# A change to a kernel

A Trainium2 kernel in Tile for eight cores. Each change is traced through the code before it is run; then its result is given, and at the end why.

## The inputs

From the reference program:

~~~python
D_MODEL = 1024
BATCH = 1
SEQ = 256
DEPTH = 1
CTX_LEN = 256
GRID_W = 64
N_MOD = 6
EPS = 1e-6
A_HEADS = 8
A_HEAD_DIM = 128
A_WIDTH = A_HEADS * A_HEAD_DIM
A_CHUNK = 64
B_GROUPS = 8
B_GROUP_DIM = 128
B_WIDTH = B_GROUPS * B_GROUP_DIM
B_CHUNK = 128
B_ROWS_PER_CHUNK = B_CHUNK // GRID_W
N_EXPERTS = 32
TOP_K = 4
D_EXPERT = 1024
SWIGLU_LIMIT = 7.0
SWIGLU_ALPHA = 1.702
MOE_BLOCK = 256
SPLITS = (A_WIDTH, A_WIDTH, A_WIDTH, A_WIDTH, A_WIDTH, B_WIDTH, B_WIDTH, D_MODEL, D_MODEL)
IN_WIDTH = 5 * A_WIDTH + 2 * B_WIDTH + 2 * D_MODEL
kernel_name = "hybrid_hgrn2_chunkmlp_moe_dit_block"
_drawn_inputs = setup_float32
def setup_float32(seed: int = 0) -> dict:
    key = jax.random.key(0)
    ks = jax.random.split(key, 24)
    nrm = lambda k, shape, s: s * jax.random.normal(k, shape, jnp.float32)
    L, E, F = DEPTH, N_EXPERTS, D_EXPERT
    return {
        'x': nrm(ks[0], (BATCH, SEQ, D_MODEL), 1.0),
        'c': nrm(ks[1], (BATCH, D_MODEL), 1.0),
        'ctx': nrm(ks[2], (BATCH, CTX_LEN, D_MODEL), 1.0),
        'c_ctx': nrm(ks[3], (D_MODEL,), 1.0),
        'norm1_g': 1.0 + nrm(ks[4], (L, D_MODEL), 0.02),
        'norm2_g': 1.0 + nrm(ks[5], (L, D_MODEL), 0.02),
        'w_mod': nrm(ks[6], (L, D_MODEL, N_MOD * D_MODEL), 0.5 * D_MODEL ** -0.5),
        'b_mod': nrm(ks[7], (L, N_MOD * D_MODEL), 0.02),
        'w_in': nrm(ks[8], (L, D_MODEL, IN_WIDTH), D_MODEL ** -0.5),
        'lb_fwd': nrm(ks[9], (L + 1, A_WIDTH), 0.1),
        'lb_bwd': nrm(ks[10], (L + 1, A_WIDTH), 0.1),
        'gnorm_g': 1.0 + nrm(ks[11], (L, A_HEAD_DIM), 0.02),
        'w_s': nrm(ks[12], (L, B_GROUPS, B_CHUNK, B_CHUNK), B_CHUNK ** -0.5),
        'b_s': nrm(ks[13], (L, B_GROUPS, B_CHUNK), 0.02),
        'w_branch_a': nrm(ks[14], (L, A_WIDTH, D_MODEL), A_WIDTH ** -0.5),
        'w_branch_b': nrm(ks[15], (L, B_WIDTH, D_MODEL), B_WIDTH ** -0.5),
        'w_out': nrm(ks[16], (L, D_MODEL, D_MODEL), D_MODEL ** -0.5),
        'w_router': nrm(ks[17], (L, D_MODEL, E), D_MODEL ** -0.5),
        'b_router': nrm(ks[18], (L, E), 0.01),
        'w1': nrm(ks[19], (L, E, D_MODEL, 2 * F), D_MODEL ** -0.5),
        'b1': nrm(ks[20], (L, E, 2 * F), 0.02),
        'w2': nrm(ks[21], (L, E, F, D_MODEL), F ** -0.5),
        'b2': nrm(ks[22], (L, E, D_MODEL), 0.02),
        'final_g': 1.0 + nrm(ks[23], (D_MODEL,), 0.02),
    }
def setup_float32(seed=0):
    import zlib
    import numpy as np
    out = dict(_drawn_inputs(seed))
    spreads = {}
    factors = {'ctx': 8.0,
     'c_ctx': 8.0,
     'norm1_g': 7.722,
     'norm2_g': 15.235,
     'lb_fwd': 8.0,
     'lb_bwd': 8.0,
     'gnorm_g': 8.0,
     'b_s': 8.0,
     'b_router': 38.012,
     'b1': 30.936,
     'b2': 64.0,
     'final_g': 8.121}
    for name, (base, spread) in spreads.items():
        noise = np.random.default_rng([zlib.crc32(name.encode()), seed]).standard_normal(out[name].shape)
        drawn = base * np.exp(spread * noise) if base else spread * noise
        out[name] = __import__('jax').numpy.asarray(drawn.astype(out[name].dtype))
    for name, factor in factors.items():
        out[name] = (out[name] * factor).astype(out[name].dtype)
    return out
def setup_inputs():
    return {k: jnp.asarray(v).astype(jnp.bfloat16) for k, v in setup_float32(0).items()}
~~~

## The kernel

This version passes the check below. Parts that the changes do not touch are left out, as marked.

~~~python
from concourse import mybir
import concourse.bass as bass
from concourse.kernels.custom_comms.mesh import (
    tile_mesh_einops_device,
)
BF = mybir.dt.bfloat16
F32 = mybir.dt.float32
I32 = mybir.dt.int32
U32 = mybir.dt.uint32
A = mybir.ActivationFunctionType
OP = mybir.AluOpType
AX = mybir.AxisListType
GROUPS = [list(range(8))]
C8 = ("core_a", "core_b", "hbm")
EPS = 1e-6
CAP = 64
DED = 12
NB = (7, 2, 3)
def input_shard_spec():
    return {
        "w_mod": (None, None, C8),
        "b_mod": (None, C8),
# ... lines 23 to 35 left out
def kernel(tc, ins, outs):
    nc = tc.nc
    V, S, T, G, SY = nc.vector, nc.scalar, nc.tensor, nc.gpsimd, nc.sync
    out = outs[0]
    SYNC = mybir.DependencyInfo(mybir.DependencyClass.Sync, mybir.DependencyReason.DATA)
    def gather(dst, src, pat, stream=None):
        tile_mesh_einops_device(tc, dst, src, repeat=pat, replica_groups=GROUPS, stream=stream)
    def rsq(dst, src, eps):
        G.tensor_scalar(dst, src, eps, None, OP.add)
        return G.tensor_tensor(dst, dst, negh[:, 0:dst.shape[1]], OP.pow)
    pid_v = nc.vector.partition_id()
    pid_sp = nc.sync.partition_id()
    with tc.sbuf_pool(name="const", bufs=1) as cp, tc.sbuf_pool(name="wt", bufs=DED) as wp, tc.sbuf_pool(name="early", bufs=1) as pe:
        xg = cp.tile([128, 8, 194], F32, name="xg")
        with tc.sbuf_pool(name="ph1", bufs=1) as p1, tc.psum_pool(name="ps1", bufs=7) as pp1:
            def bank(dt=F32, shape=(128, 512), name="bk"):
                return pp1.tile(list(shape), dt, name=name, tag="bk")
            xt = pe.tile([128, 4, 1024], BF, name="xt", tag="E2")
            SY.dma_start(out=xt[:, 0:2], in_=ins["x"][0].rearrange("(t p) d -> p t d", p=128))
            rows = p1.tile([16, 128], BF, name="rows")
# ... lines 56 to 58 left out
            wm = pe.tile([128, 8, 768], BF, name="wm", tag="E1")
# ... lines 60 to 62 left out
            bm = p1.tile([6, 128], BF, name="bm")
            rowb = p1.tile([21, 128], BF, name="rowb")
# ... lines 65 to 67 left out
            wr = p1.tile([128, 32], BF, name="wr")
            SY.dma_start(out=wr[:], in_=ins["w_router"][0])
            wi = pe.tile([128, 9, 8, 128], BF, name="wi", tag="E4")
            winv = ins["w_in"][0].rearrange("(k p) (s h c) -> p k s h c", p=128, s=9, h=8)
            ORDER = [6, 5, 2, 3, 0, 1, 4, 7, 8]
# ... lines 73 to 76 left out
            ws = p1.tile([128, 128], BF, name="ws")
            late += [SY.dma_start(out=ws[:], in_=ins["w_s"][0, 0])]
            bsr = p1.tile([1, 128], BF, name="bsr")
            late += [SY.dma_start(out=bsr[:], in_=ins["b_s"][0])]
            wbb = p1.tile([128, 8, 128], BF, name="wbb")
            late += [SY.dma_start(out=wbb[:], in_=ins["w_branch_b"][0].rearrange("(k p) c -> p k c", p=128))]
            wba = p1.tile([128, 8, 128], BF, name="wba")
            late += [SY.dma_start(out=wba[:], in_=ins["w_branch_a"][0].rearrange("(k p) c -> p k c", p=128))]
            xs = p1.tile([128, 2, 128], BF, name="xs")
            late += [SY.dma_start(out=xs[:], in_=ins["x"][0].rearrange("(t p) (h c) -> p t h c", p=128, h=8)[:, :, bass.ds(pid_sp, 1), :].rearrange("p t o c -> p t (o c)"))]
            wo = p1.tile([128, 8, 128], BF, name="wo")
            late += [SY.dma_start(out=wo[:], in_=ins["w_out"][0].rearrange("(k p) c -> p k c", p=128))]
            brt = cp.tile([128, 32], BF, name="brt")
            late += [SY.dma_start(out=brt[:], in_=ins["b_router"][:, :].broadcast_to([128, 32]))]
            b1t = cp.tile([4, 2048], BF, name="b1t")
            late += [SY.dma_start(out=b1t[:], in_=ins["b1"][0])]
            b2t = cp.tile([4, 1024], BF, name="b2t")
            late += [SY.dma_start(out=b2t[:], in_=ins["b2"][0])]
            fgr = cp.tile([128, 256], BF, name="fgr")
            late += [SY.dma_start(out=fgr[:], in_=ins["final_g"].rearrange("(q n) -> q n", q=4).unsqueeze(0).broadcast_to([32, 4, 256]))]
            pieces = {}
            def after(dma, *prods):
                for p in prods:
                    tc.add_manual_dep(dma.ins, p.ins.name, SYNC, reason="exchange first")
            def load(n, tile=None, prods=()):
                e, j = n // 12, n % 12
                if tile is None:
                    tile = wp.tile([128, 2048], BF, name="wt", tag="wt")[:]
                if j < 8:
                    i = SY.dma_start(out=tile, in_=ins["w1"][0, e].rearrange("(k p) f -> p k f", p=128)[:, j])
                else:
                    m = j - 8
                    i = SY.dma_start(out=tile.rearrange("p (a f) -> p a f", a=8), in_=ins["w2"][0, e].rearrange("(k p) f -> p k f", p=128)[:, :, 256 * m:256 * m + 256])
                after(i, *prods)
                pieces[e, j] = tile
            nxt = 0
            idb = cp.tile([128, 128], BF, name="idb")
            V.memset(idb[:], 1.0)
            G.affine_select(out=idb[:], in_=idb[:], pattern=[[-1, 128]], compare_op=OP.is_equal, fill=0.0, base=0, channel_multiplier=1)
            idf = p1.tile([128, 128], F32, name="idf")
            V.memset(idf[:], 1.0)
            G.affine_select(out=idf[:], in_=idf[:], pattern=[[-1, 128]], compare_op=OP.is_equal, fill=0.0, base=0, channel_multiplier=1)
            onesb = cp.tile([128, 128], BF, name="onesb")
            V.memset(onesb[:], 1.0)
            onesm = cp.tile([128, 128], BF, name="onesm")
            V.memset(onesm[:], 1.0 / 128)
            negh = cp.tile([128, 2], F32, name="negh")
            V.memset(negh[:], -0.5)
            epst = cp.tile([128, 1], F32, name="epst")
            V.memset(epst[:], EPS)
            onesf = cp.tile([128, 128], F32, name="onesf")
            V.memset(onesf[:], 1.0)
            sel6 = p1.tile([6, 6, 2, 2], BF, name="sel6")
# ... lines 130 to 132 left out
            mF = p1.tile([128, 64], I32, name="mF")
            mB = p1.tile([128, 64], I32, name="mB")
# ... lines 135 to 139 left out
            with tc.manual_schedule(engines={mybir.EngineType.Activation, mybir.EngineType.PE, mybir.EngineType.DVE}):
                S.preload_act_table_set("sigmoid_and_others")
                S.dma_start(out=bm[:], in_=ins["b_mod"][0].rearrange("(k p) -> k p", p=128))
                S.dma_start(out=rowb[0:8, :], in_=ins["norm1_g"][0].rearrange("(k p) -> k p", p=128))
                S.dma_start(out=rowb[8:16, :], in_=ins["norm2_g"][0].rearrange("(k p) -> k p", p=128))
                pr = bank(BF, (128, 16), "pr")
                T.transpose(pr[:], rows[:], idb[0:16, 0:16])
                ssq = p1.tile([128, 4], F32, name="ssq")
                rs1 = p1.tile([128, 4], F32, name="rs1")
                junk = p1.tile([128, 1024], BF, name="junk", tag="T4")
                junk2 = p1.tile([128, 1024], BF, name="junk2", tag="DE")
                xn = pe.tile([128, 4, 1024], F32, name="xn", tag="E3")
                nrm = []
                def norm(h):
                    S.activation(junk[:], xt[:, 2 * h], A.Square, scale=1.0 / 32, accum_out=ssq[:, 2 * h:2 * h + 1])
                    V.tensor_tensor_reduce(junk2[:], xt[:, 2 * h + 1], xt[:, 2 * h + 1], 1.0 / 1024, 0.0, OP.mult, OP.add, ssq[:, 2 * h + 1:2 * h + 2])
                    nrm.append(rsq(rs1[:, 2 * h:2 * h + 2], ssq[:, 2 * h:2 * h + 2], EPS))
                    for t in (2 * h, 2 * h + 1):
                        V.tensor_scalar(xn[:, t], xt[:, t], rs1[:, t:t + 1], None, OP.mult)
                ccol = p1.tile([128, 16], F32, name="ccol")
                csg = p1.tile([128, 16], F32, name="csg")
                sc = p1.tile([128, 2, 2, 8], BF, name="sc")
# ... lines 162 to 167 left out
                norm(1)
                def later(inst):
                    after(inst, nrm[1])
                triu = cp.tile([128, 128], BF, name="triu")
                V.memset(triu[:], 1.0)
                later(G.affine_select(out=triu[:], in_=triu[:], pattern=[[1, 128]], compare_op=OP.is_ge, fill=0.0, base=0, channel_multiplier=-1))
                sel4 = cp.tile([4, 4, CAP], BF, name="sel4")
                V.memset(sel4[:], 1.0)
                later(G.affine_select(out=sel4[:], in_=sel4[:], pattern=[[-1, 4], [0, CAP]], compare_op=OP.is_equal, fill=0.0, base=0, channel_multiplier=1))
                iot = cp.tile([128, CAP], F32, name="iot")
                later(G.iota(out=iot[:], pattern=[[1, CAP]], base=1, channel_multiplier=0, allow_small_or_imprecise_dtypes=True))
                ioe = cp.tile([128, 32], F32, name="ioe")
                later(G.iota(out=ioe[:], pattern=[[1, 32]], base=0, channel_multiplier=0, allow_small_or_imprecise_dtypes=True))
                bq = cp.tile([128, 128], F32, name="bq")
# ... lines 182 to 184 left out
                SC = p1.tile([128, 2, 256], BF, name="SC")
                V.memset(SC[:], 0.0)
                kh = p1.tile([128, 2, 256], BF, name="kh")
                V.memset(kh[:], 0.0)
                Xc = p1.tile([128, 2, 2, 257], F32, name="Xc")
                V.memset(Xc[:, :, :, 0:1], 0.0)
                iop = cp.tile([128, 16], F32, name="iop")
                later(G.iota(out=iop[:], pattern=[[-1, 16]], base=0, channel_multiplier=1, allow_small_or_imprecise_dtypes=True))
                mk8 = cp.tile([128, 8, 128], BF, name="mk8")
                V.memset(mk8[:], 0.0)
                pt = {}
                def turn(k, ts):
                    if k not in pt:
                        pt[k] = bank(F32, (128, 512), "pt")
                    for t in ts:
                        T.transpose(pt[k][:, 128 * t:128 * t + 128], xn[:, t, 128 * k:128 * k + 128], idf[:])
# ... lines 201 to 203 left out
                for k in range(8):
                    for j in range(6):
                        T.matmul(pm[:, j], wm[:, k, 128 * j:128 * j + 128], sc[:, :, :, k], start=(k == 0 and j == 0), stop=False, skip_group_check=True)
                T.matmul(pm[:], bm[:], sel6[:], start=False, stop=True, skip_group_check=True)
                msg1 = p1.tile([128, 12], F32, name="msg1")
                m1 = V.tensor_reduce(msg1[:].rearrange("p (j c) -> p j c", c=2), pm[:].rearrange("p j h c -> p j c h"), AX.X, OP.add)
                for i in wil[1:]:
                    after(i, m1)
                modg = cp.tile([128, 8, 12], F32, name="modg")
                gather(modg[:], msg1[:], "R p f -> S p R f", stream="m")
                for k in range(5):
                    turn(k, (2, 3))
                prb = bank(BF, (128, 21), "prb")
                T.transpose(prb[:], rowb[:], idb[0:21, 0:21])
                cols = cp.tile([128, 21], F32, name="cols")
                V.tensor_copy(cols[:], prb[:])
                dl = p1.tile([128, 2], F32, name="dl")
                V.tensor_tensor(dl[:], cols[:, 16:20:2], cols[:, 17:20:2], OP.subtract)
                lb = p1.tile([128, 2], F32, name="lb")
                olb = p1.tile([128, 2], F32, name="olb")
                nolb = p1.tile([128, 2], F32, name="nolb")
# ... lines 225 to 228 left out
                A1 = p1.tile([128, 2, 8], F32, name="A1")
                for c in range(2):
                    V.scalar_tensor_tensor(A1[:, c], mod[:, 8:16, c], 1.0, cols[:, 0:8], OP.add, OP.mult)
                A2 = cp.tile([128, 8], F32, name="A2")
                own = p1.tile([128, 3], F32, name="own")
                hT = pe.tile([128, 8, 512], BF, name="hT", tag="E2")
                def zA(s, n, ps=None):
                    ps = bank(F32, (128, n), "z")[:] if ps is None else ps
                    for k in range(8):
                        T.matmul(ps, wi[:, s, k], hT[:, k, 0:n], start=(k == 0), stop=(k == 7), skip_group_check=True)
                    return ps
                for k in range(8):
# ... lines 241 to 246 left out
                for k in range(8):
                    for t in range(2):
                        T.matmul(pv[:, t], hT[:, k, 128 * t:128 * t + 128], wi[:, 6, k], start=(k == 0 and t == 0), stop=(k == 7), skip_group_check=True)
                    T.matmul(pu_[:], wi[:, 5, k], hT[:, k, 0:256], start=(k == 0), stop=(k == 7), skip_group_check=True)
                er = p1.tile([128, 256], F32, name="er", tag="Ta")
                S.activation(er[:], pv[:].rearrange("p t c -> p (t c)"), A.Erf, scale=0.7071067811865476)
                eu = p1.tile([128, 256], F32, name="eu", tag="Tc")
                S.activation(eu[:], pu_[:], A.Erf, scale=0.7071067811865476)
                vg = p1.tile([128, 2, 128], F32, name="vg")
                V.scalar_tensor_tensor(vg[:].rearrange("p t c -> p (t c)"), er[:], 1.0, pv[:].rearrange("p t c -> p (t c)"), OP.add, OP.mult)
                msg2 = p1.tile([128, 12], F32, name="msg2")
# ... lines 258 to 264 left out
                stg = p1.tile([128, 8, 12], F32, name="stg")
                gather(stg[:], msg2[:], "R p f -> S p R f", stream="s")
                ug = p1.tile([128, 256], F32, name="ug")
                V.scalar_tensor_tensor(ug[:], eu[:], 1.0, pu_[:], OP.add, OP.mult)
# ... lines 269 to 272 left out
                wrs = p1.tile([128, 32], F32, name="wrs")
                V.tensor_scalar(wrs[:], wr[:], own[:, 1:2], None, OP.mult)
                wrf = p1.tile([128, 32], F32, name="wrf")
                V.tensor_copy(wrf[:], wr[:])
                s2b = p1.tile([128, 128], F32, name="s2b")
                V.tensor_scalar(s2b[:], onesf[:], own[:, 2:3], None, OP.mult)
                sg = p1.tile([128, 2, 512], F32, name="sg", tag="T4")
                kl = p1.tile([128, 2, 2, 512], F32, name="kl", tag="KL")
                kk, lf = kl[:, 0], kl[:, 1]
                for d in range(2):
                    S.activation(sg[:, d], zA(2 + d, 512), A.Sigmoid)
                S.preload_act_table_set("natural_log_exp_and_others")
                for d in range(2):
                    S.activation(lf[:, d], sg[:, d], A.Ln, scale=olb[:, d:d + 1], bias=lb[:, d:d + 1])
                    V.tensor_scalar(kk[:, d], sg[:, d], nolb[:, d:d + 1], olb[:, d:d + 1], OP.mult, OP.add)
                def sigm(name, ps):
                    u = p1.tile([128, 256], F32, name=name)
                    V.tensor_scalar(u[:], ps, -43.0, None, OP.max)
                    S.activation(u[:], u[:], A.Exp, scale=-1.0)
                    S.activation(u[:], u[:], A.Ln, bias=onesf[:, 0:1])
                    S.activation(u[:], u[:], A.Exp, scale=-1.0)
                    return u
                pzq = zA(0, 256)
                qq = sigm("qq", pzq)
                de = p1.tile([128, 4, 2, 256], F32, name="de", tag="DE")
# ... lines 298 to 302 left out
                g3 = p1.tile([128, 3, 2, 4], F32, name="g3")
                def scan(d, c):
                    V.tensor_tensor_scan(Xc[:, d, c, 1:257], onesf[:, 0:1].broadcast_to([128, 256]), lf[:, d, 256 * c:256 * c + 256], 0.0, OP.mult, OP.add)
                for d in range(2):
# ... lines 307 to 317 left out
                qs = p1.tile([128, 2, 256], BF, name="qs")
                ks = p1.tile([128, 2, 256], BF, name="ks")
                qb = p1.tile([128, 2, 256], BF, name="qb")
                ke = p1.tile([128, 2, 256], BF, name="ke")
                kd = p1.tile([128, 2, 256], BF, name="kd")
# ... lines 323 to 325 left out
                V.tensor_tensor(ke[:].rearrange(by, t=64), En.rearrange(by, t=64), gk, OP.mult)
                S.copy(ks[:], En)
                pvt = bank(F32, (128, 4, 128), "zt")
                for t in range(4):
                    for k in range(8):
                        T.matmul(pvt[:, t], hT[:, k, 128 * t:128 * t + 128], wi[:, 1, k], start=(k == 0 and t == 0), stop=(k == 7), skip_group_check=True)
                vt = p1.tile([128, 4, 128], BF, name="vt")
                S.copy(vt[:], pvt[:])
                pzo = zA(4, 256)
                pzg = pp1.tile([128, 2, 256], F32, name="pzg", tag="gate", bufs=1)
                for i in range(2):
                    for k in range(8):
                        T.matmul(pzg[:, i], wi[:, 7 + i, k], hT[:, k, 0:256], start=(i == 0 and k == 0), stop=(k == 7), skip_group_check=True)
                pw = bank(BF, (128, 128), "pw")
                T.transpose(pw[:], ws[:], idb[:])
                wsT = p1.tile([128, 128], BF, name="wsT")
                V.tensor_copy(wsT[:], pw[:])
                mv = p1.tile([128, 2, 2], F32, name="mv")
                rv = p1.tile([128, 2], F32, name="rv")
                vn = p1.tile([128, 2, 128], BF, name="vn")
# ... lines 346 to 352 left out
                kT = p1.tile([128, 8, 128], BF, name="kT")
                def turnk(h, src):
                    pk = bank(BF, (128, 4, 128), "pk")
                    for d in range(2):
                        for t in range(2):
                            T.transpose(pk[:, 2 * d + t], src[:, d, 128 * t:128 * t + 128], idb[:])
                    V.tensor_copy(kT[:, h:h + 4], pk[:])
                turnk(0, ke)
                V.tensor_tensor(Ep, Ep, qq[:].unsqueeze(1).broadcast_to([128, 2, 256]), OP.mult)
                S.copy(qs[:], Ep)
                G.tensor_tensor(qb[:].rearrange(by, t=64), Ep.rearrange(by, t=64), gq, OP.mult)
                V.tensor_tensor(kd[:], Ec, kk[:, :, 256:512], OP.mult)
                so = sigm("so", pzo)
                for d in range(2):
                    hv = slice(32 * d, 32 * d + 32)
                    V.tensor_copy(kh[:, d].rearrange("p (c t) -> p c t", t=64)[:, :, hv], En[:, d].rearrange("p (c t) -> p c t", t=64)[:, :, hv])
                for d in range(2):
# ... lines 370 to 376 left out
                    for b in range(2):
                        r = slice(64 * b, 64 * b + 64)
                        V.copy_predicated(scv[r, b:4:2], msk[r].unsqueeze(1).broadcast_to([64, 2, 64]), psc[r, b:4:2])
                pu = [bank(F32, (128, 4, 128), "pu%d" % b) for b in range(2)]
                for n in range(3):
                    for d in range(2):
                        c = n if d == 0 else 3 - n
                        r = slice(64 * (c % 2), 64 * (c % 2) + 64)
                        T.matmul(pu[c % 2][:, 2 * d + c // 2], kT[r, 2 * d + c // 2], vt[r, c // 2], start=True, stop=True)
                psb = bank(F32, (128, 288), "psb")
                T.matmul(psb[:, 256:288], s2b[:], wrf[:], start=True, stop=True, skip_group_check=True)
                for t in range(2):
                    V.tensor_scalar(vn[:, t], vg[:, t], mv[:, t, 0:1], rv[:, t:t + 1], OP.subtract, OP.mult)
                    tt = slice(128 * t, 128 * t + 128)
                    T.matmul(psb[:, tt], vn[:, t], wsT[:], start=False, stop=False, skip_group_check=True)
                    T.matmul(psb[:, tt], onesb[0:1, :], bsr[:], start=False, stop=True, skip_group_check=True)
                turnk(4, kd)
                ps0 = bank(F32, (128, 2, 128), "ps0")
                for d in range(2):
                    for t in range(2):
                        T.matmul(ps0[:, d], kT[:, 4 + 2 * d + t], vt[:, 2 + t], start=(t == 0 and d == 0), stop=(t == 1), skip_group_check=True)
                St = p1.tile([128, 4, 2, 128], F32, name="St", tag="T4")
                Sp = p1.tile([128, 4, 2, 128], BF, name="Sp")
                S.copy(St[:, 0], ps0[:])
                S.copy(Sp[:, 0], ps0[:])
                for n in range(1, 4):
                    for d in range(2):
                        c = n - 1 if d == 0 else 4 - n
                        V.scalar_tensor_tensor(St[:, n, d], St[:, n - 1, d], g3[:, 2, d, c:c + 1], pu[c % 2][:, 2 * d + c // 2], OP.mult, OP.add)
                    S.copy(Sp[:, n], St[:, n])
                V.scalar_tensor_tensor(so[:], so[:], cols[:, 20:21], pzo, OP.mult, OP.mult)
                msgb = p1.tile([128, 160], F32, name="msgb")
                V.scalar_tensor_tensor(msgb[:, 0:128].bitcast(BF), ug[:], 0.5, psb[:, 0:256], OP.mult, OP.mult)
                V.tensor_copy(msgb[:, 128:160], psb[:, 256:288])
                ygb = p1.tile([128, 8, 160], F32, name="ygb")
                gather(ygb[:], msgb[:], "R p f -> S p R f", stream="b")
                po = bank(F32, (128, 256), "po")
                for n in range(4):
                    for d in range(2):
                        c = n if d == 0 else 3 - n
                        cc = slice(64 * c, 64 * c + 64)
                        T.matmul(po[:, cc], Sp[:, n, d], qb[:, d, cc], start=(n == 0 and d == 0), stop=False, skip_group_check=True)
                for t in range(2):
                    tt = slice(128 * t, 128 * t + 128)
                    for d in range(2):
                        T.matmul(po[:, tt], vt[:, t], SC[:, d, tt], start=False, stop=(d == 1), skip_group_check=True)
                osq = p1.tile([128, 256], BF, name="osq")
                S.activation(osq[:], po[:], A.Square)
                pq = bank(F32, (128, 256), "pq")
                T.matmul(pq[:], onesm[:], osq[:], start=True, stop=True)
                ro = p1.tile([128, 256], F32, name="ro")
# ... lines 428 to 430 left out
                msg3 = p1.tile([128, 256], BF, name="msg3")
                m3 = V.tensor_tensor(msg3[:], so[:], ro[:], OP.mult)
                yga = p1.tile([128, 8, 256], BF, name="yga")
                gather(yga[:], msg3[:], "R p f -> S p R f", stream="a")
                for _ in range(NB[1]):
                    load(nxt, None, (m3,))
                    nxt += 1
                S.preload_act_table_set("sigmoid_and_others")
                gs = p1.tile([128, 2, 256], F32, name="gs")
                S.activation(gs[:], pzg[:], A.Sigmoid)
                S.preload_act_table_set("natural_log_exp_and_others")
                px = bank(BF, (128, 256), "px")
                for t in range(2):
                    T.transpose(px[:, 128 * t:128 * t + 128], xs[:, t], idb[:])
                xT = p1.tile([128, 256], F32, name="xT", tag="Ta")
                V.tensor_copy(xT[:], px[:])
# ... lines 447 to 455 left out
                msg4 = p1.tile([128, 256], BF, name="msg4")
                m4 = V.tensor_tensor(msg4[:], gs[:, 0], gs[:, 1], OP.add)
                mg = p1.tile([128, 8, 256], BF, name="mg")
                gather(mg[:], msg4[:], "R p f -> S p R f", stream="g")
                for _ in range(NB[2]):
                    load(nxt, None, (m4,))
                    nxt += 1
                pidf = cp.tile([128, 1], F32, name="pidf")
# ... lines 464 to 466 left out
                cb = cp.tile([128, 32], F32, name="cb")
# ... lines 468 to 472 left out
                xN = p1.tile([128, 2, 128], F32, name="xN", tag="Tb")
                xNb = p1.tile([128, 2, 128], BF, name="xNb")
                xq = p1.tile([128, 2, 128], BF, name="xq")
                msg5 = p1.tile([128, 194], F32, name="msg5")
# ... lines 477 to 479 left out
                for t in range(2):
# ... lines 481 to 483 left out
                    T.matmul(pst[:, 33 * t:33 * t + 32], xN[:, t], wrs[:], start=True, stop=True)
                    T.transpose(pxn[:, t], xNb[:, t], idb[:])
                    T.matmul(pst[:, 33 * t + 32:33 * t + 33], xq[:, t], onesb[:, 0:1], start=True, stop=True)
                m5a = V.tensor_copy(msg5[:, 0:128].bitcast(BF), pxn[:].rearrange("p t d -> p (t d)"))
                m5 = S.copy(msg5[:, 128:194], pst[:])
                gather(xg[:], msg5[:], "R p f -> S p R f", stream="x")
                g2r = cp.tile([128, 1024], F32, name="g2r")
                dg = p1.tile([128, 8, 128], BF, name="dg")
                dh = p1.tile([128, 8, 128], BF, name="dh")
                g2h = p1.tile([128, 8], BF, name="g2h")
# ... lines 494 to 496 left out
                for h in range(2):
                    pg = bank(F32, (128, 4, 128), "pg")
                    for k in range(4):
                        T.matmul(pg[:, k], dg[:, 4 * h + k], idb[:], start=True, stop=False)
                        T.matmul(pg[:, k], dh[:, 4 * h + k], idb[:], start=False, stop=True)
                    S.copy(g2r[:, 512 * h:512 * h + 512], pg[:].rearrange("p k n -> p (k n)"))
            while nxt < DED:
                load(nxt, None, (m5, m5a))
                nxt += 1
            for tag, cnt in (("E1", 3), ("E3", 4), ("E4", 4), ("E2", 2)):
                big = pe.tile([128, cnt, 2048], BF, name="w" + tag, tag=tag)
                for m in range(cnt):
                    load(nxt, big[:, m], (m5, m5a))
                    nxt += 1
        with tc.sbuf_pool(name="ph2", bufs=1) as p2, tc.psum_pool(name="ps2", bufs=1) as pp2:
            acc = [[pp2.tile([128, 512], F32, name="acc%d%d" % (t, h)) for h in range(2)] for t in range(2)]
            def bank2(dt=F32, shape=(128, 512), name="b2"):
                return pp2.tile(list(shape), dt, name=name, tag="b2", bufs=4)
            xgb = xg[:].rearrange("p r f -> p (r f)").bitcast(BF).rearrange("p (r f) -> p r f", r=8)
            st = p2.tile([128, 66], F32, name="st")
            V.tensor_reduce(st[:], xg[:, :, 128:194].rearrange("p r n -> p n r"), AX.X, OP.add)
            rs2 = p2.tile([128, 2], F32, name="rs2")
            S.activation(rs2[:], st[:, 32:66:33], A.Ln, bias=epst[:])
            S.activation(rs2[:], rs2[:], A.Exp, scale=-0.5)
            lg = p2.tile([128, 2, 32], F32, name="lg")
            m8 = p2.tile([128, 2, 8], F32, name="m8")
            ix = p2.tile([128, 2, 8], U32, name="ix")
# ... lines 524 to 527 left out
            xnb = p2.tile([128, 2, 8, 128], BF, name="xnb")
            for t in range(2):
                V.tensor_scalar(xnb[:, t], xgb[:, :, 128 * t:128 * t + 128], rs2[:, t:t + 1], None, OP.mult)
            ixf = p2.tile([128, 2, 4], F32, name="ixf")
            V.tensor_copy(ixf[:], ix[:, :, 0:4])
            nm = p2.tile([128, 2], F32, name="nm")
            V.tensor_scalar(nm[:], m8[:, :, 0], -1.0, None, OP.mult)
            ex = p2.tile([128, 2, 32], F32, name="ex")
            for t in range(2):
                S.activation(ex[:, t], lg[:, t], A.Exp, bias=nm[:, t:t + 1])
            hit = p2.tile([128, 8, 32], F32, name="hit")
            V.tensor_tensor(hit[:], ioe[:].unsqueeze(1).broadcast_to([128, 8, 32]), ixf[:].rearrange("p t j -> p (t j)").unsqueeze(2).broadcast_to([128, 8, 32]), OP.is_equal)
            mk = p2.tile([128, 2, 32], F32, name="mk")
            V.tensor_reduce(mk[:], hit[:].rearrange("p (t j) e -> p t e j", t=2), AX.X, OP.add)
            V.tensor_tensor(ex[:], ex[:], mk[:], OP.mult)
            sm = p2.tile([128, 2], F32, name="sm")
            V.tensor_reduce(sm[:], ex[:], AX.X, OP.add)
            V.reciprocal(sm[:], sm[:])
            mo = p2.tile([128, 2, 4], BF, name="mo")
            V.tensor_copy(mo[:], mk[:, :, bass.ds(pid_v * 4, 4)])
            wo_ = p2.tile([128, 2, 4], F32, name="wo_")
            V.tensor_tensor(wo_[:], ex[:, :, bass.ds(pid_v * 4, 4)], sm[:].unsqueeze(2).broadcast_to([128, 2, 4]), OP.mult)
            prk = bank2(F32, (128, 2, 4), "prk")
            T.matmul(prk[:, 0], triu[:], mo[:, 0], start=True, stop=True)
            T.matmul(prk[:, 1], onesb[:], mo[:, 0], start=False, stop=False, skip_group_check=True)
            T.matmul(prk[:, 1], triu[:], mo[:, 1], start=False, stop=True, skip_group_check=True)
            sl = p2.tile([128, 2, 4], F32, name="sl")
            V.tensor_tensor(sl[:], prk[:], mo[:], OP.mult)
            over = p2.tile([128, 2, 4], F32, name="over")
            V.scalar_tensor_tensor(over[:], sl[:], float(CAP), wo_[:], OP.is_gt, OP.mult)
            pcn = bank2(F32, (128, 4), "pcn")
            for t in range(2):
                T.matmul(pcn[:], onesb[:], mo[:, t], start=(t == 0), stop=(t == 1))
            cnt = p2.tile([128, 1], I32, name="cnt")
            V.tensor_reduce(cnt[:], pcn[:], AX.X, OP.max)
            OH = p2.tile([128, 8, CAP], BF, name="OH")
            V.tensor_tensor(OH[:], iot[:].unsqueeze(1).broadcast_to([128, 8, CAP]), sl[:].rearrange("p t e -> p (t e)").unsqueeze(2).broadcast_to([128, 8, CAP]), OP.is_equal)
            OW = p2.tile([128, 8, CAP], BF, name="OW")
            G.tensor_tensor(OW[:], OH[:], wo_[:].rearrange("p t e -> p (t e)").unsqueeze(2).broadcast_to([128, 8, CAP]), OP.mult)
            hg = p2.tile([128, 8, 4, CAP], BF, name="hg")
            for k in range(8):
                pgt = bank2(F32, (128, 4 * CAP), "pgt")
                for t in range(2):
                    T.matmul(pgt[:], xnb[:, t, k], OH[:, 4 * t:4 * t + 4].rearrange("p e s -> p (e s)"), start=(t == 0), stop=(t == 1))
                dst = hg[:, k].rearrange("p e s -> p (e s)")
                if k % 2:
                    V.tensor_scalar(dst, pgt[:], A2[:, k:k + 1], mod[:, 24 + k, 0:1], OP.mult, OP.add)
                else:
                    S.activation(dst, pgt[:], A.Identity, scale=A2[:, k:k + 1], bias=mod[:, 24 + k, 0:1])
            pwt = bank2(BF, (128, 2, 2, 128), "pwt")
            for t in range(2):
                for q in range(2):
                    T.transpose(pwt[:, q, t], OW[:, 4 * t + 2 * q:4 * t + 2 * q + 2].rearrange("p e s -> p (e s)"), idb[:])
            cw = p2.tile([128, 2, 2, 128], BF, name="cw")
            V.tensor_copy(cw[:], pwt[:])
            with tc.manual_schedule(engines={mybir.EngineType.Activation}):
                ysb = [p2.tile([128, 1024], BF, name="ysb%d" % q) for q in range(2)]
                def overflow():
                    big = [pe.tile([128, c, 2048], BF, name="o" + g, tag=g) for g, c in (("E1", 3), ("E3", 4), ("E4", 4), ("E2", 2))]
                    ow = [b[:, m] for b, c in zip(big, (3, 4, 4, 2)) for m in range(c)]
                    hd = p2.tile([128, 8, 256], BF, name="hd")
                    for k in range(8):
                        ph = bank2(BF, (128, 2, 128), "ph")
                        for t in range(2):
                            T.transpose(ph[:, t], xnb[:, t, k], idb[:])
                        V.tensor_scalar(hd[:, k], ph[:].rearrange("p t n -> p (t n)"), A2[:, k:k + 1], mod[:, 24 + k, 0:1], OP.mult, OP.add)
                    with tc.For_i(0, 4) as e:
                        es = p2.tile([4, 128], BF, name="es")
                        V.tensor_copy(es[:], sel4[:, bass.ds(e, 1), 0:1].rearrange("p a b -> p (a b)").broadcast_to([4, 128]))
                        ov_ = p2.tile([128, 2], F32, name="ov_")
                        V.tensor_copy(ov_[:].unsqueeze(2), over[:, :, bass.ds(e, 1)])
                        for j in range(12):
                            if j < 8:
                                SY.dma_start(out=ow[j], in_=ins["w1"][0, bass.ds(e, 1)].rearrange("o (k p) f -> p k (o f)", p=128)[:, j])
                            else:
                                SY.dma_start(out=ow[j].rearrange("p (a f) -> p a f", a=8), in_=ins["w2"][0, bass.ds(e, 1)].rearrange("o (k p) f -> p k (o f)", p=128)[:, :, 256 * j - 2048:256 * j - 1792])
                        for t in range(2):
                            tt = slice(128 * t, 128 * t + 128)
                            ad = p2.tile([128, 1024], BF, name="ad", bufs=1)
                            at = p2.tile([128, 8, 128], BF, name="at", bufs=1)
                            for f in range(2):
                                pzd = [bank2(F32, (128, 512), "pd%d" % i) for i in range(2)]
                                for i in range(2):
                                    ff = slice(1024 * i + 512 * f, 1024 * i + 512 * f + 512)
                                    T.matmul(pzd[i][:], es[:], b1t[:, ff], start=True, stop=False)
                                    for k in range(8):
                                        T.matmul(pzd[i][:], hd[:, k, tt], ow[k][:, ff], start=False, stop=(k == 7))
                                gd = p2.tile([128, 512], F32, name="gd", bufs=1)
                                sd = p2.tile([128, 512], F32, name="sd", bufs=1)
                                V.tensor_scalar(gd[:], pzd[0][:], 7.0, None, OP.min)
                                S.activation(sd[:], gd[:], A.Sigmoid, scale=1.702)
                                V.tensor_tensor(gd[:], gd[:], sd[:], OP.mult)
                                V.tensor_scalar(sd[:], pzd[1][:], 7.0, -7.0, OP.min, OP.max)
                                V.scalar_tensor_tensor(ad[:, 512 * f:512 * f + 512], sd[:], 1.0, gd[:], OP.add, OP.mult)
                            pat = bank2(BF, (128, 8, 128), "pat")
                            for j in range(8):
                                T.transpose(pat[:, j], ad[:, 128 * j:128 * j + 128], idb[:])
                            V.tensor_copy(at[:], pat[:])
                            for m in range(4):
                                mm = slice(256 * m, 256 * m + 256)
                                pyd = bank2(F32, (128, 256), "pyd")
                                T.matmul(pyd[:], es[:], b2t[:, mm], start=True, stop=False)
                                for j in range(8):
                                    T.matmul(pyd[:], at[:, j], ow[8 + m].rearrange("p (a f) -> p a f", a=8)[:, j], start=False, stop=(j == 7))
                                yd = p2.tile([128, 256], BF, name="yd", bufs=1)
                                V.scalar_tensor_tensor(yd[:], pyd[:], ov_[:, t:t + 1], g2r[:, mm], OP.mult, OP.mult)
                                T.matmul(acc[t][m // 2][:, 256 * (m % 2):256 * (m % 2) + 256], idb[:], yd[:], start=False, stop=True, skip_group_check=True)
                for e in range(4):
                    zg = bank2(F32, (128, 8, CAP), "zg")
                    zl = bank2(F32, (128, 8, CAP), "zl")
                    for k in range(-1, 8):
                        for f in range(16):
                            dst = (zg if f < 8 else zl)[:, f % 8]
                            if k < 0:
                                T.matmul(dst, b1t[:, 128 * f:128 * f + 128], sel4[:, e], start=(f % 8 == 0), stop=False, skip_group_check=True)
                            else:
                                T.matmul(dst, pieces[e, k][:, 128 * f:128 * f + 128], hg[:, k, e], start=False, stop=(k == 7), skip_group_check=True)
                    gt = p2.tile([128, 8, CAP], F32, name="gt", bufs=2)
                    sgm = p2.tile([128, 8, CAP], F32, name="sgm", bufs=2)
                    li = p2.tile([128, 8, CAP], F32, name="li", bufs=2)
                    ac = p2.tile([128, 8, CAP], BF, name="ac", bufs=2)
                    for f in range(2):
                        v = slice(4 * f, 4 * f + 4)
                        V.tensor_scalar(gt[:, v], zg[:, v], 7.0, None, OP.min)
                        S.activation(sgm[:, v], gt[:, v], A.Sigmoid, scale=1.702)
                        V.tensor_scalar(li[:, v], zl[:, v], 7.0, -7.0, OP.min, OP.max)
                        V.scalar_tensor_tensor(li[:, v], li[:, v], 1.0, gt[:, v], OP.add, OP.mult)
                        V.tensor_tensor(ac[:, v], li[:, v], sgm[:, v], OP.mult)
                    if e == 3:
                        most = nc.values_load(cnt[0:1, 0:1], min_val=0, max_val=256)
                        with tc.If(most > CAP):
                            overflow()
                        S.preload_act_table_set("natural_log_exp_and_others")
                    r = slice(64 * (e % 2), 64 * (e % 2) + 64)
                    py = [bank2(F32, (128, 512), "py%d" % h) for h in range(2)]
                    if e == 3:
                        msg6 = p2.tile([128, 8, 256], BF, name="msg6")
                    for m in range(4):
                        mm = slice(256 * m, 256 * m + 256)
                        half = slice(256 * (m % 2), 256 * (m % 2) + 256)
                        pym = py[m // 2][r, half]
                        T.matmul(pym, sel4[:, e], b2t[:, mm], start=True, stop=False, skip_group_check=True)
                        w = pieces[e, 8 + m].rearrange("p (a f) -> p a f", a=8)
                        for j in range(8):
                            T.matmul(pym, ac[:, j], w[:, j], start=False, stop=(j == 7), skip_group_check=True)
                        V.tensor_tensor(ysb[e // 2][r, mm], pym, g2r[r, mm], OP.mult)
                        if e % 2:
                            q = e // 2
                            for t in range(2):
                                T.matmul(acc[t][m // 2][:, half], cw[:, q, t], ysb[q][:, mm], start=(q == 0 and m % 2 == 0), stop=(q == 1), skip_group_check=True)
                                if q == 1:
                                    (V.tensor_copy, S.copy)[t](msg6[:, 4 * t + m], acc[t][m // 2][:, half])
                    for _ in range(12):
                        if nxt < 48:
                            load(nxt)
                            nxt += 1
                rx = p2.tile([128, 8, 256], BF, name="rx")
                tile_mesh_einops_device(tc, rx[:], msg6[:], rearrange="R (S p) m n -> S (p m) R n", replica_groups=GROUPS, stream="r")
                pz = bank2(F32, (128, 256), "pz")
                for t in range(2):
                    for q in range(4):
                        T.matmul(pz[:], mk8[:, 4 * t + q], xgb[:, 2 * q:2 * q + 2, 128 * t:128 * t + 128], start=(t == 0 and q == 0), stop=False)
                for r in range(8):
                    T.matmul(pz[:], idb[:], rx[:, r], start=False, stop=(r == 7))
                fsq = p2.tile([128, 256], F32, name="fsq")
                fss = p2.tile([128, 1], F32, name="fss")
                S.activation(fsq[:], pz[:], A.Square, scale=1.0 / 32, accum_out=fss[:])
                red = p2.tile([128, 256], F32, name="red")
                V.tensor_tensor(red[:], pz[:], fgr[:], OP.mult)
                pf = bank2(F32, (128, 1), "pf")
                T.matmul(pf[:], bq[:], fss[:], start=True, stop=True)
                rf = p2.tile([128, 1], F32, name="rf")
                S.activation(rf[:], pf[:], A.Ln, bias=epst[:])
                S.activation(rf[:], rf[:], A.Exp, scale=-0.5)
                ov = out[0].rearrange("(R tl) (q n) -> (tl q) R n", R=8, q=4)
                res = p2.tile([128, 256], BF, name="res")
                V.tensor_scalar(res[:, 0:128], red[:, 0:128], rf[:], None, OP.mult)
                S.activation(res[:, 128:256], red[:, 128:256], A.Copy, scale=rf[:])
                fin = p2.tile([128, 8, 256], BF, name="fin")
                for g in range(2):
                    gg = slice(64 * g, 64 * g + 64)
                    gather(fin[gg], res[gg], "R p f -> S p R f", stream="f%d" % g)
                    (SY, S)[g].dma_start(out=ov[gg], in_=fin[gg])
~~~

## The check

Each version is built for the chip and then run in the instruction-level simulator with its race detector on. The run must end, and the outputs must be finite and agree with the reference within bounds. A version can fail by a data race, a semaphore race, a deadlock, NaN or inf, wrong values, a read of memory that it has not written, or a refusal by the build. The simulator fills memory that was never written with NaN and refuses most reads of bytes that still belong to an earlier tile. Tile gives a tile its slot at its first write; tiles of one tag take their slots in the order in which the code first writes them, while other ready work may be reordered; a deadlock over slots is found when the kernel is built.

## Change 1, to the kernel above

~~~diff
--- before.py
+++ after.py
@@ -632,6 +632,22 @@
                                 yd = p2.tile([128, 256], BF, name="yd", bufs=1)
                                 V.scalar_tensor_tensor(yd[:], pyd[:], ov_[:, t:t + 1], g2r[:, mm], OP.mult, OP.mult)
                                 T.matmul(acc[t][m // 2][:, 256 * (m % 2):256 * (m % 2) + 256], idb[:], yd[:], start=False, stop=True, skip_group_check=True)
+                def y(e, m):
+                    r = slice(64 * (e % 2), 64 * (e % 2) + 64)
+                    mm = slice(256 * m, 256 * m + 256)
+                    pym = py[m // 2][r, 256 * (m % 2):256 * (m % 2) + 256]
+                    T.matmul(pym, sel4[:, e], b2t[:, mm], start=True, stop=False, skip_group_check=True)
+                    w = pieces[e, 8 + m].rearrange("p (a f) -> p a f", a=8)
+                    for j in range(8):
+                        T.matmul(pym, ac[:, j], w[:, j], start=False, stop=(j == 7), skip_group_check=True)
+                def ysc(e, m):
+                    r = slice(64 * (e % 2), 64 * (e % 2) + 64)
+                    mm = slice(256 * m, 256 * m + 256)
+                    V.tensor_tensor(ysb[e // 2][r, mm], py[m // 2][r, 256 * (m % 2):256 * (m % 2) + 256], g2r[r, mm], OP.mult)
+                def comb(e, m):
+                    q = e // 2
+                    for t in range(2):
+                        T.matmul(acc[t][m // 2][:, 256 * (m % 2):256 * (m % 2) + 256], cw[:, q, t], ysb[q][:, 256 * m:256 * m + 256], start=(q == 0 and m % 2 == 0), stop=(q == 1), skip_group_check=True)
                 for e in range(4):
                     zg = bank2(F32, (128, 8, CAP), "zg")
                     zl = bank2(F32, (128, 8, CAP), "zl")
@@ -653,40 +669,52 @@
                         V.tensor_scalar(li[:, v], zl[:, v], 7.0, -7.0, OP.min, OP.max)
                         V.scalar_tensor_tensor(li[:, v], li[:, v], 1.0, gt[:, v], OP.add, OP.mult)
                         V.tensor_tensor(ac[:, v], li[:, v], sgm[:, v], OP.mult)
-                    if e == 3:
-                        most = nc.values_load(cnt[0:1, 0:1], min_val=0, max_val=256)
-                        with tc.If(most > CAP):
-                            overflow()
-                        S.preload_act_table_set("natural_log_exp_and_others")
-                    r = slice(64 * (e % 2), 64 * (e % 2) + 64)
                     py = [bank2(F32, (128, 512), "py%d" % h) for h in range(2)]
                     if e == 3:
-                        msg6 = p2.tile([128, 8, 256], BF, name="msg6")
+                        break
                     for m in range(4):
-                        mm = slice(256 * m, 256 * m + 256)
-                        half = slice(256 * (m % 2), 256 * (m % 2) + 256)
-                        pym = py[m // 2][r, half]
-                        T.matmul(pym, sel4[:, e], b2t[:, mm], start=True, stop=False, skip_group_check=True)
-                        w = pieces[e, 8 + m].rearrange("p (a f) -> p a f", a=8)
-                        for j in range(8):
-                            T.matmul(pym, ac[:, j], w[:, j], start=False, stop=(j == 7), skip_group_check=True)
-                        V.tensor_tensor(ysb[e // 2][r, mm], pym, g2r[r, mm], OP.mult)
+                        y(e, m)
+                        ysc(e, m)
                         if e % 2:
-                            q = e // 2
-                            for t in range(2):
-                                T.matmul(acc[t][m // 2][:, half], cw[:, q, t], ysb[q][:, mm], start=(q == 0 and m % 2 == 0), stop=(q == 1), skip_group_check=True)
-                                if q == 1:
-                                    (V.tensor_copy, S.copy)[t](msg6[:, 4 * t + m], acc[t][m // 2][:, half])
+                            comb(e, m)
                     for _ in range(12):
                         if nxt < 48:
                             load(nxt)
                             nxt += 1
-                rx = p2.tile([128, 8, 256], BF, name="rx")
-                tile_mesh_einops_device(tc, rx[:], msg6[:], rearrange="R (S p) m n -> S (p m) R n", replica_groups=GROUPS, stream="r")
+            with tc.manual_schedule(engines={mybir.EngineType.Activation, mybir.EngineType.PE, mybir.EngineType.DVE}):
+                for _ in range(7):
+                    T.matmul(py[0][:], idb[:], xnb[:, 0, 0:4], start=True, stop=True, skip_group_check=True)
+                most = nc.values_load(cnt[0:1, 0:1], min_val=0, max_val=256)
+                with tc.If(most > CAP):
+                    overflow()
+                S.preload_act_table_set("natural_log_exp_and_others")
+                msg6 = p2.tile([128, 8, 256], BF, name="msg6")
                 pz = bank2(F32, (128, 256), "pz")
+                def put(m):
+                    half = slice(256 * (m % 2), 256 * (m % 2) + 256)
+                    for t in range(2):
+                        (V.tensor_copy, S.copy)[t](msg6[:, 4 * t + m], acc[t][m // 2][:, half])
+                y(3, 0)
+                ysc(3, 0)
+                y(3, 1)
+                ysc(3, 1)
+                comb(3, 0)
+                put(0)
                 for t in range(2):
                     for q in range(4):
                         T.matmul(pz[:], mk8[:, 4 * t + q], xgb[:, 2 * q:2 * q + 2, 128 * t:128 * t + 128], start=(t == 0 and q == 0), stop=False)
+                y(3, 2)
+                ysc(3, 2)
+                comb(3, 1)
+                put(1)
+                y(3, 3)
+                ysc(3, 3)
+                comb(3, 2)
+                put(2)
+                comb(3, 3)
+                put(3)
+                rx = p2.tile([128, 8, 256], BF, name="rx")
+                tile_mesh_einops_device(tc, rx[:], msg6[:], rearrange="R (S p) m n -> S (p m) R n", replica_groups=GROUPS, stream="r")
                 for r in range(8):
                     T.matmul(pz[:], idb[:], rx[:, r], start=False, stop=(r == 7))
                 fsq = p2.tile([128, 256], F32, name="fsq")
~~~

### Trace

1. The hunks in order.
 - Hunk 1 adds `y(e, m)`, `ysc(e, m)` and `comb(e, m)`. They touch `py` (tag "b2"), `ac`, `pieces`, `ysb`, `acc` and `cw`.
 - Hunk 2a: for e = 3 the loop makes `py` and breaks. Trips 0 to 2 call the helpers. The `values_load`, `If`, preload and `msg6` leave the loop.
 - Hunk 2b opens a second `manual_schedule` over Activation, PE and DVE. It holds seven matmuls into `py[0]`, the `If`, `msg6`, `pz`, an interleaved tail for e = 3, then `rx` and the exchange. The final norm and output lines now sit in this block.

2. Names. Do the helpers see the right tiles? `py` and `ac` are locals of `kernel`, looked up at call time. In trips 0 to 2 the calls come after `ac` and `py` of that trip. At the break, `ac` is trip 3's tile, fully written by the `f` loop, and `py` was made just before the break. `ysb` and `overflow` are Python locals that outlive the first `with`. `cnt` is the I32 tile by then. All names are bound.

3. Loads skipped by the break. `nxt` is 25 at the loop's start (12 plus 3+4+4+2 = 13). Trip 0 loads 25 to 36, trip 1 loads 37 to 47, and trip 2 finds 48. Trip 3 had nothing to load, so the break loses no piece. `pieces[3, 8..11]` are n = 44 to 47, loaded in trip 1.

4. New matmuls. `T.matmul(py[0][:], idb[:], xnb[:, 0, 0:4], start=True, stop=True, ...)`: K = 128, M = 128, and 4 × 128 = 512 fp32 columns, exactly one 2 KiB bank. Both operands are bf16 in SBUF; `idb` was made in phase 1 and `xnb[:, 0]` was written by the loop over `t`. A flat output with a two-dimensional moving operand also appears in the `pz` line, with equal element counts. All 128 partitions of `py[0]` now hold finite leftovers. Can these reach a result? `ysc(3, 0)` reads only partitions 64 to 127, columns 0 to 255, after `y(3, 0)` opens with `start=True`. By the Trainium skill's PSUM page, that clears the bits of the bank on the quadrants written and overwrites. The next eight matmuls add. Nothing reads partitions 0 to 63, so the leftovers stop there.

5. Does `y(3, 1)` damage `y(3, 0)`? Its `start=True` clears bits in the same bank and quadrants 2 and 3, but not data. `y(3, 0)` has already issued its nine matmuls, and PSUM writes land in issue order on TensorE. Columns 256 to 511 are disjoint from columns 0 to 255. The same holds for `py[1]` with m = 2, 3. The DVE read by `ysc(3, 0)` beside `y(3, 1)`'s write is in one bank of one tile, a pair that Tile orders.

6. Slots of "b2": four, beside four `acc` banks, eight in all. First writes now run: `zg`, `zl` of trip 3, then `py[0]` at the new matmuls, then the overflow tiles, then `pz`, `py[1]` and `pf`. Can `py[0]`, held across the `If`, starve the overflow? `zg` and `zl` end with the `gt` and `li` reads, leaving three slots.
 - The eight `ph` tiles are one at a time.
 - For f = 0, `pd0` and `pd1` take two. For f = 1, `pd0` takes the third, and `pd1` takes the slot of the first `pd0`, whose only reader, `V.tensor_scalar(gd[:], pzd[0][:], ...)`, is earlier in program order.
 - `pat` and each `pyd` then reuse slots whose reads precede them.
 
 In the last `For_i` trip the same holds, since each tile's readers lie inside the trip. After the block: `py[0]`, `pz`, `py[1]`, `pf` make four. No shortage is found.

7. Fixed order on three engines: is there a cycle?
 - PE: seven warm matmuls, y0, y1, comb0, `pz` (8), y2, comb1, y3, comb2, comb3, then `rx` into `pz`.
 - DVE: ysc0, ysc1, put0, ysc2, put1, ysc3, put2, put3.
 - ACT: put0 to put3, then Square.
 
 comb0 needs ysc0, which needs y0. put0 needs comb0. comb1 shares bank `acc[t][0]` with put0's reads and waits for put0, which needs only comb0 and ysc1 behind it. ysc3 needs y3, which follows comb1; comb1 needs ysc1, already past. comb3 shares `acc[t][1]` with put2, which needs comb2. Every wait points to an earlier line of the code, so this order has no cycle.

8. `acc` values. For e = 1, `comb(1, 0)` has start true and clears bits of bank `acc[t][0]`; `comb(1, 1)` has start false on cleared columns and overwrites. For m = 2, 3 the other bank behaves alike. The overflow adds with `start=False` after trip 1 and before `comb(3, ...)`, as its place in the code gives. `comb(3, m)` adds, reading `ysb[1][:, mm]`: partitions 0 to 63 from `ysc(2, m)`, 64 to 127 from `ysc(3, m)`. `put(m)` follows `comb(3, m)` for each m. `put(0)` reads half 0 while `comb(3, 1)` adds to half 1 without a clear, so no sum is lost.

9. `pz` group. It opens with start at t = 0, q = 0, and stays open over y2, y3 and the combs. Does another start hit its bank? `pz` holds its own slot until Square and `red` have read it; `y(3, 2)` starts in `py[1]`, a different bank. The added matmuls carry `skip_group_check`. Columns 0 to 255 accumulate to the end.

10. `msg6`, `rx`, exchange. `msg6[:, 4 * t + m]` for t in 0..1 and m in 0..3 fills all eight rows before the exchange. `rx` is only read by the `r` loop after it. Phase 1 already places exchanges in a three-engine manual block.

11. The `If`. `cnt` and `over` are written before the loop. `overflow()` overwrites tags E1 to E4, whose pieces n = 12 to 24 belong to e = 1 and e = 2, piece 0; trip 2's matmuls end those reads, and Tile holds the new writes behind them. Trip 3's pieces lie in "wt". The table preload stays after the overflow's Sigmoid, and trip 3's Sigmoids precede it on ACT.

12. Weighing. No new read lacks a writer, no bank is shared wrongly, and slots and order close. The riskiest access is `py[0]`, written before the conditional and held through it; the three slots left and the `start=True` in `y(3, 0)` close it. The residue is builder behaviour of a conditional inside a wider manual block. The warm matmuls have a timing purpose, yet the version computes the full result. A pass is forecast.

Verdict before the run: it passes the check (chance of passing: 82 in 100).

### Result

The version deadlocked.

~~~text
concourse.bass_interp.DeadlockException: Deadlock detected!
Tile ph_1817 (needed by I-1811, BassTileConditionalBlock from kernel.py::688) is waiting for a slot of tag 'b2' of pool 'ps2' (bufs=4); only 1 of that tag's slots is held (by py0_1785), but this control-flow block can't start until as many are free as its body uses.
If the tiles on a line above must be live at the same time, raise bufs= for their tag or give some of them another tag.
Core 0, ins I-2113, InstLoadActFuncSet from kernel.py::690 deadlocked waiting for instruction I-1811, BassTileConditionalBlock from kernel.py::688 to start in instruction I-2113
Core 0, ins I-2116, InstMatmult from kernel.py::639 deadlocked waiting for instruction I-1811, BassTileConditionalBlock from kernel.py::688 to start in instruction I-2116
Core 0, ins I-2117, InstMatmult from kernel.py::642 deadlocked waiting for instruction I-2116, InstMatmult from kernel.py::639 to start in instruction I-2117
Core 0, ins I-2118, InstMatmult from kernel.py::642 deadlocked waiting for instruction I-2117, InstMatmult from kernel.py::642 to start in instruction I-2118
Core 0, ins I-2119, InstMatmult from kernel.py::642 deadlocked waiting for instruction I-2118, InstMatmult from kernel.py::642 to start in instruction I-2119
Core 0, ins I-2124, InstMatmult from kernel.py::642 deadlocked waiting for instruction I-2123, 
~~~

## Trying a fix

The message says that the conditional of line 688 needs a slot of "b2" for `ph`, with `bufs=4` and one held by `py0`. The block starts only when as many slots are free as its body uses. In `overflow()`, `pd0` and `pd1` are made twice per `t`, so the body can use all four; step 6 counted single tiles and accepted three. The change's seven matmuls first write `py[0]` before the `If`, and `y(3, 0)` and `ysc(3, 0)` use it after, so its slot cannot be freed. Line 690's preload, line 639's bias matmul and line 642's weight matmuls queue behind; the message is cut after them. The warm matmuls need a target that is finished before the `If`. A tile of their own gives it, and `py[0]` takes its slot in `y(3, 0)`. More slots would not fit, since four `acc` banks fill the rest.

~~~diff
--- before.py
+++ after.py
@@ -683,6 +683,7 @@
                             nxt += 1
             with tc.manual_schedule(engines={mybir.EngineType.Activation, mybir.EngineType.PE, mybir.EngineType.DVE}):
+                warm = bank2(F32, (128, 512), "warm")
                 for _ in range(7):
-                    T.matmul(py[0][:], idb[:], xnb[:, 0, 0:4], start=True, stop=True, skip_group_check=True)
+                    T.matmul(warm[:], idb[:], xnb[:, 0, 0:4], start=True, stop=True, skip_group_check=True)
                 most = nc.values_load(cnt[0:1, 0:1], min_val=0, max_val=256)
                 with tc.If(most > CAP):
~~~

`warm` has no use after its seven matmuls, and trip 3's `zg` and `zl` are read before the `If`, so all four slots can be free when the block starts. Afterwards `py[0]`, `pz`, `py[1]` and `pf` make four. The new risks are a tile that is written and never read, and a fault in the rearranged tail or in the conditional within the three-engine manual block, which the deadlock could have hidden. Neither shows in the code, so a pass is likely. Chance of passing: 85 in 100.

The patched version passed the check.

The run confirms that the block can start once `py[0]` has no use before it, and that a tile written and never read is accepted. It does not show whether three free slots would be too few for a smaller body. The patched version was not run on a chip. The patch cures the fault for the check and gives up no part of the change: all seven matmuls stay ahead of the `If`. The printed code shows no second place to mend.

## Why change 1 failed

The rule comes from the message: a control-flow block starts only when a tag has as many free slots as the block's whole body uses, if, as with "b2" here, the body uses no tile of that tag written before the block. A tile of such a tag whose uses are kept on both sides of the block, as `manual_schedule` keeps those of `py[0]` here, therefore lessens what the body may count on. In the kernel before the change, trip 3's `py` tiles were made and first written after the `If`, so no "b2" tile was live across it.

On a chip. The build stops while the instructions are being ordered, so no program exists and nothing reaches a chip.

The trace in hindsight. Step 6 went wrong. It rotated `ph`, `pd0`, `pd1`, `pat` and `pyd` through "three slots" as if each body tile claimed its slot on its own, although Tile schedules an `If` as one discrete unit. The printed code showed the conflict: `bufs=4` for "b2", an overflow body with more tiles than that, and `py[0]` written before the `If` and used after it.

Step 7's PE list goes from "seven warm matmuls" to "y0" and leaves out the conditional, so its claim of no cycle did not cover the edge that closes one. Step 12 repeats the error with "the three slots left".

To carry over. When a change leaves a tile's first write ahead of a control-flow block such as a `tc.If` and its last use behind it, where `manual_schedule` (as here) or a dependency keeps that use behind the block, and the block's body uses no tile of that tag written before the block, count that slot as taken and check that the tag still has as many free slots as the block's whole body uses. Reuse inside the body does not let the block start with fewer.
